# A change to a kernel

A Trainium2 kernel in raw Bass for eight cores. Each change is traced through the code before it is run; then its result is given, and at the end why.

## The inputs

From the reference program:

~~~python
D_MODEL = 1024
BATCH = 8
SEQ = 2048
DEPTH = 2
DEC_BATCH = 128
DEC_SEQ = 4
PAST_LEN = 16384
PAGE_SIZE = 128
EXPAND = 2
D_MIX = EXPAND * D_MODEL
D_A = D_MIX // 2
D_B = D_MIX - D_A
N_HEADS_A = 8
HEAD_DIM_A = D_A // N_HEADS_A
N_HEADS_B = 8
CONV_A_W = 31
CONV_B_W = 3
D_IN = 3 * D_A + 4 * D_B
RMS_EPS = 1e-6
LN_EPS = 1e-5
kernel_name = "hybrid_conformer_shortconv_decode_step"
def setup_inputs(seed: int = 0) -> dict:
    key = jax.random.key(seed)
    ks = jax.random.split(key, 14)
    f32 = jnp.float32
    x_prompt = jax.random.normal(ks[0], (BATCH, SEQ, D_MODEL), f32)
    x_sample = jax.random.normal(ks[1], (DEC_BATCH, DEC_SEQ, D_MODEL), f32)
    state_conv_a = 0.5 * jax.random.normal(ks[2], (DEPTH, DEC_BATCH, CONV_A_W - 1, D_A), f32)
    state_conv_b = 0.5 * jax.random.normal(ks[3], (DEPTH, DEC_BATCH, CONV_B_W - 1, D_B), f32)
    norm_g = 1.0 + 0.02 * jax.random.normal(ks[4], (DEPTH, D_MODEL), f32)
    w_in = jax.random.normal(ks[5], (DEPTH, D_MODEL, D_IN), f32) * D_MODEL ** -0.5
    conv_a_w = jax.random.normal(ks[6], (DEPTH, CONV_A_W, D_A), f32) * CONV_A_W ** -0.5
    conv_a_b = 0.01 * jax.random.normal(ks[7], (DEPTH, D_A), f32)
    ln_a_g = 1.0 + 0.02 * jax.random.normal(ks[8], (DEPTH, D_A), f32)
    ln_a_b = 0.01 * jax.random.normal(ks[9], (DEPTH, D_A), f32)
    conv_b_w = jax.random.normal(ks[10], (DEPTH, CONV_B_W, D_B), f32) * CONV_B_W ** -0.5
    w_out = jax.random.normal(ks[11], (DEPTH, D_MIX, D_MODEL), f32) * D_MIX ** -0.5
    final_g = 1.0 + 0.02 * jax.random.normal(ks[12], (D_MODEL,), f32)
    return {"x_prompt": x_prompt, "x_sample": x_sample,
            "state_conv_a": state_conv_a, "state_conv_b": state_conv_b,
            "norm_g": norm_g, "w_in": w_in, "conv_a_w": conv_a_w, "conv_a_b": conv_a_b,
            "ln_a_g": ln_a_g, "ln_a_b": ln_a_b, "conv_b_w": conv_b_w, "w_out": w_out,
            "final_g": final_g}
~~~

## The kernel

This version passes the check below. Parts that the changes do not touch are left out, as marked.

~~~python
from contextlib import ExitStack
import numpy as np
import concourse.bass as bass
import concourse.mybir as mybir
from concourse.bass_utils import run_bass_kernel_spmd
F32 = mybir.dt.float32
BF16 = mybir.dt.bfloat16
AF = mybir.ActivationFunctionType
ALU = mybir.AluOpType
N_CORES = 8
D = 1024
DEPTH = 2
SEQ = 2048
NS = 16
DS = 4
NSD = NS * DS
T = SEQ + NSD
KC = 8
WA = 31
WB = 3
RMS_EPS = 1e-6
LN_EPS = 1e-5
BLOCKS = [(0, 424), (424, 424), (848, 424), (1272, 424), (1696, 416)]
NB = len(BLOCKS)
BW = 424
NPL = SEQ - BLOCKS[-1][0]
NW = 10
HP = 16
HQ = NPL // 2
QN = SEQ // 2
UQ = HP + QN
UHN = (WA - 1) * NS
USW = NS * (WA - 1 + DS)
NM = 4
NT = 8
RW = BW + 4 * (NM - 1)
NR = 2
NSQ = 4
VHN = (WB - 1) * NS
VSW = NS * (WB - 1 + DS)
A, B = "A", "B"
class Rot:
    def __init__(self, ids):
        self.ids = list(ids)
        self.i = 0
    def next(self):
        v = self.ids[self.i % len(self.ids)]
        self.i += 1
        return v
def weight_order():
    order, at = [], {}
# ... lines 52 to 66 left out
W_ORDER, W_AT = weight_order()
def weight_user():
    user = {}
    for (kind, l, n), i in W_AT.items():
        if kind == A:
            for k, what in enumerate(("gate", "val", "z")):
                user[i + k] = (what, 8 * l + n, NB - 1)
        elif kind == B:
            for k, what in enumerate(("bz", "bg", "bc", "bh")):
                user[i + k] = (what, 8 * l + n, NB - 1)
        else:
            for k in range(4):
                user[i + k] = ("out", 4 * l + n, NB - 1, KC - 1)
    return user
W_USER = weight_user()
def plan():
    out = []
    th, tt, d2, ac, rr, banks = Rot(range(2)), Rot(range(2)), Rot(range(2)), Rot(range(2)), Rot(range(3)), Rot(range(8))
    w = {"loaded": 0, "dead": 0}
    def add(what, *key, at=None):
        out.append((what, key, at))
    def wload(n, gate=None):
        for _ in range(n):
            if w["loaded"] < len(W_ORDER) and w["loaded"] < w["dead"] + NW:
                add("wload", w["loaded"], at=gate)
                w["loaded"] += 1
    def wneed(i):
        wload(i - w["loaded"])
    def squares(n, b):
        for kp in range(4):
            add("sq", n, b, kp)
    def sums(n, b, bank):
        for kp in range(4):
            add("ss", n, b, kp, at=bank)
    def root(n, b):
        add("rr", n, b, at=rr.next())
    def stats(n, b, bank):
        squares(n, b)
        sums(n, b, bank)
        root(n, b)
    def apply(n, b, ks=range(KC)):
        for k in ks:
            add("ha", n, b, k)
    def final(b, ks, split=False):
        for k in ks:
            if split:
                add("fscale", b, k)
                add("fmul", b, k)
            else:
                add("fin", b, k)
            if k % 2:
                add("ystore", b, k // 2)
    def norm(n, b, ks):
        if n < DEPTH:
            apply(n, b, ks)
        else:
            final(b, ks)
    def conv(h, p, bk):
        for half in range(2):
            add("conv", h, p, half, at=bk[half])
        for half in range(2):
            add("cast", h, p, half, at=bk[half])
    bd = {}
    def mean(h, b, bank):
        add("mean", h, b, at=bank)
        add("d2", h, b, at=(bank, d2.next()))
        bd[h, b] = bank
    def var(h, b, bank):
        add("var", h, b, at=bank)
    def rstd(h, b, bank):
        add("rstd", h, b, at=(bank, 2 if b == NB - 1 else b % 2))
    tt_of = {}
    def norm_tt(h, b):
        tt_of[h, b] = tt.next()
        add("tt", h, b, at=(bd[h, b], tt_of[h, b]))
    def silu(h, b):
        add("silu", h, b, at=tt_of[h, b])
    def y(h, b):
        add("y", h, b, at=tt_of[h, b])
    th_of = {}
    def tanh(h, b, bank):
        th_of[h, b] = th.next()
        add("tanh", h, b, at=(bank, th_of[h, b]))
    def glu(h, b, bank):
        add("u", h, b, at=(bank, th_of[h, b]))
        add("copy", h, b)
    def pipe(at, b, cur, prev, prev2):
        tail = cur is None and b == 3
        if at == 0 and tail:
            var(prev, 4, 7)
            rstd(prev, 4, 7)
        if at == 1:
            if b == 3 and prev is not None and not tail:
                var(prev, 4, 7)
            if b == 1 and prev is not None:
                bk = (1, 7) if cur is not None else (6, 7)
                for i in range(2):
                    var(prev, 2 + i, bk[i])
                for i in range(2):
                    rstd(prev, 2 + i, bk[i])
            if b == 4 and cur is not None:
                for i in range(2):
                    var(cur, i, 2 + i)
                for i in range(2):
                    rstd(cur, i, 2 + i)
                if prev is not None:
                    rstd(prev, 4, 7)
            if b == 3 and cur is not None:
                conv(cur, 0, (4, 5))
            if b == 0 and prev is not None:
                conv(prev, 1, (4, 5))
            if b == 2 and prev is not None:
                conv(prev, 2, (6, 7))
            if b == 0 and prev is not None and prev != 0:
                y(prev, 0)
                y(prev, 1)
            if b == 2 and prev is not None:
                y(prev, 2)
                y(prev, 3)
            if b == 4 and cur is None:
                y(prev, 4)
        if at == 2:
            if b == 0 and prev is not None:
                mean(prev, 2, 4)
            if b == 2 and prev is not None:
                mean(prev, 4, 6)
            if b == 3 and cur is not None:
                mean(cur, 0, 4)
            if b == 1 and prev is not None:
                norm_tt(prev, 2)
                norm_tt(prev, 3)
            if b == 4 and cur is not None:
                norm_tt(cur, 0)
                norm_tt(cur, 1)
            if tail:
                norm_tt(prev, 4)
        if at == 3:
            if b == 0 and prev is not None:
                mean(prev, 3, 5)
            if b == 3 and cur is not None:
                mean(cur, 1, 5)
            if b == 0 and prev2 is not None:
                y(prev2, 4)
            if b == 1 and prev is not None:
                silu(prev, 2)
                silu(prev, 3)
            if b == 4 and cur is not None:
                silu(cur, 0)
                silu(cur, 1)
            if tail:
                silu(prev, 4)
    def late_single(b, prev2):
        if b == 0 and prev2 is not None:
            norm_tt(prev2, 4)
            silu(prev2, 4)
    def out_block(o, b, next_bank, hook=None):
        for m in range(KC):
            bk = next_bank()
            add("out", o, b, m, at=bk)
            add("add", o, b, m, at=bk)
            if hook is not None:
                hook(m)
    def samples(h):
        j = h % 8
        w["dead"] += 3
        if j == 7:
            wload(1)
        add("samp", h, 0)
        wload(1 if j == 7 else 2)
        add("samp", h, 1)
        if j < 7:
            add("hista", h + 1)
    step_banks = ((2, 3, 1), (0, 2, 3), (1, 0, 2), (3, 1, 2), (0, 1, 0))
    def first_head():
        wneed(3)
        bk = [((0, 1, 2), (3, 4, 5))[b % 2] for b in range(NB - 1)]
        def gate(b):
            add("gate", 0, b, at=bk[b][0])
        def value_z(b):
            add("val", 0, b, at=bk[b][1])
            add("z", 0, b, at=bk[b][2])
        def evac(b):
            tanh(0, b, bk[b][0])
            glu(0, b, bk[b][1])
            add("sz", 0, b, at=bk[b][2])
        stats(0, 0, 6)
        add("cw_a", 0)
        add("cw_b")
        add("bias", at=7)
        add("cbias", at=7)
        apply(0, 0)
        gate(0)
        stats(0, 1, 7)
        apply(0, 1)
        value_z(0)
        stats(0, 2, 6)
        apply(0, 2)
        gate(1)
        value_z(1)
        evac(0)
        evac(1)
        add("cmat16")
        add("prep", 0)
        stats(0, 3, 7)
        apply(0, 3)
        gate(2)
        value_z(2)
        stats(0, 4, 6)
        evac(2)
        apply(0, 4, range(4))
        gate(3)
        value_z(3)
        add("hista", 0)
        evac(3)
        wload(1, gate=("u", 0, 3))
        sg, sv, sz = step_banks[4]
        conv(0, 0, (6, 7))
        apply(0, 4, range(4, 8))
        add("hist", 0)
        add("gate", 0, 4, at=sg)
        tanh(0, 4, sg)
        mean(0, 0, 6)
        add("val", 0, 4, at=sv)
        glu(0, 4, sv)
        mean(0, 1, 7)
        add("z", 0, 4, at=sz)
        add("sz", 0, 4, at=sz)
        var(0, 0, 4)
        var(0, 1, 5)
        rstd(0, 0, 4)
        rstd(0, 1, 5)
        add("prep", 1)
        samples(0)
    def a_step(h, b, cur, prev, prev2):
        l, j = divmod(h, 8)
        sg, sv, sz = step_banks[b]
        def extra(at):
            if h == 1 and b == 0:
                if at == 0:
                    norm_tt(0, 0)
                    norm_tt(0, 1)
                elif at == 1:
                    silu(0, 0)
                    silu(0, 1)
                elif at == 2:
                    y(0, 0)
                    y(0, 1)
            if h == 8:
                if b < 3 and at == 2:
                    apply(1, b + 2)
                if b == 0 and at == 1:
                    squares(1, 4)
                elif b == 0 and at == 3:
                    sums(1, 4, 6)
                    root(1, 4)
        pipe(0, b, cur, prev, prev2)
        extra(0)
        add("gate", h, b, at=sg)
        tanh(h, b, sg)
        pipe(1, b, cur, prev, prev2)
        late_single(b, prev2)
        extra(1)
        add("val", h, b, at=sv)
        glu(h, b, sv)
        pipe(2, b, cur, prev, prev2)
        extra(2)
        add("z", h, b, at=sz)
        add("sz", h, b, at=sz)
        pipe(3, b, cur, prev, prev2)
        extra(3)
        if b == NB - 1:
            samples(h)
        elif b == 2:
            wload((0, 2, 3, 3, 2, 3, 3, 3)[j], gate=("u", h, 2))
    pend = []
    def taps(h, b, acc):
        add("taps", h, b, at=acc)
    def flush():
        while pend:
            h, b = pend.pop(0)
            acc = ac.next()
            taps(h, b, acc)
            add("yb", h, b, at=acc)
    def b_step(h, b, first, mid=None):
        l, j = divmod(h, 8)
        last = b == NB - 1
        prev = 8 * l + 7
        if first:
            bz, bg, bc, bh = ((2, 3, 0, 1), (0, 1, 2, 3), (0, 1, 2, 3), (2, 3, 0, 1), (0, 1, 2, 3))[b]
            pipe(0, b, None, prev, prev - 1)
        else:
            bz, bg = banks.next(), banks.next()
        add("bz", h, b, at=bz)
        if b == 2:
            add("bhist", h)
        if first:
            pipe(1, b, None, prev, prev - 1)
        add("szb", h, b, at=bz)
        if first:
            late_single(b, prev - 1)
        add("bg", h, b, at=bg)
        add("gbz", h, b, at=bg)
        if first:
            pipe(2, b, None, prev, prev - 1)
        if pend and pend[0][1] % 2:
            flush()
        if not first:
            bc = banks.next()
        slot = th.next()
        add("bc", h, b, at=bc)
        add("cg", h, b, at=(bc, slot))
        if mid is not None:
            mid()
        if not first:
            bh = banks.next()
        add("bh", h, b, at=bh)
        if first:
            pipe(3, b, None, prev, prev - 1)
        add("v", h, b, at=(bh, slot))
        if not first:
            flush()
        pend.append((h, b))
        if last and not first:
            flush()
    add("consts")
    wload(1)
    wload(2, gate=("x", 0, 3))
    add("um")
    wload(2)
    b0_rot = ((2, 3, 6, 7, 0, 1), (0, 1, 4, 5, 6, 7, 2, 3), (0, 1, 4, 5, 2, 3), (2, 3, 4, 5, 0, 1), (0, 1, 4, 5, 6, 7, 2, 3))
    out_rot = ((0, 2, 3, 1), (1, 0, 2, 1, 0, 2, 3, 2), (3, 1, 0, 2), (0, 3, 2, 1), (2, 3, 1, 2, 3, 1, 0, 3))
    for l in range(DEPTH):
        for j in range(8):
            h = 8 * l + j
            if h == 0:
                first_head()
                continue
            prev = h - 1 if j else None
            prev2 = h - 2 if j > 1 else None
            wneed(W_AT[A, l, j] + (7 if j == 4 else 3))
            for b in range(NB):
                a_step(h, b, h, prev, prev2)
                if j == 4 and b >= 1:
                    out_block(4 * l, b - 1, Rot(out_rot[b]).next)
                if j == 5 and b == 0:
                    out_block(4 * l, NB - 1, Rot(out_rot[b]).next)
                    w["dead"] += 4
                if b == 0 and j == 0:
                    add("hista", h)
                if b == 3:
                    add("hist", h)
                    if j + 1 < 8:
                        add("prep", h + 1)
        if l == 0:
            add("histb")
        for j in range(8):
            h = 8 * l + j
            o = {0: 1, 3: 2, 7: 3}.get(j)
            wneed(W_AT[B, l, j] + (8 if o else 4))
            if j == 6 and l + 1 < DEPTH:
                add("prep", 8)
            if l == 0 and j == 1:
                add("cw_a", 1)
            if l == 0 and j in (1, 4):
                add("oacopy", j // 4)
            n = l + 1
            end = n == DEPTH
            def out_norm(b):
                if j == 7 and b == 1:
                    stats(n, 0, banks.next())
                def hook(m):
                    if j != 7 or b == 0:
                        return
                    if b == 1 and m >= 4:
                        norm(n, 0, [2 * m - 8, 2 * m - 7])
                    elif b in (2, 3) and m == 1:
                        stats(n, b - 1, banks.next())
                        if end:
                            final(b - 1, range(4), True)
                    elif b == 4 and m == 0:
                        squares(n, 3)
                        if end:
                            final(2, range(4, KC), True)
                    elif b == 4 and m == 4:
                        sums(n, 3, banks.next())
                        root(n, 3)
                        if end:
                            final(3, range(4), True)
                out_block(4 * l + o, b, banks.next, hook)
                if j == 7 and b == 3 and end:
                    final(1, range(4, KC))
                elif j == 7 and b == 4:
                    norm(n, 3 if end else 1, range(4 if end else 0, KC))
            for b in range(NB):
                if j == 0:
                    b_step(h, b, True)
                    if b == NB - 1:
                        w["dead"] += 4
                    wload(4)
                    out_block(4 * l + o, b, Rot(b0_rot[b]).next)
                    if b == 1:
                        add("astore", l)
                    if b % 2:
                        hp, bp = pend.pop(0)
                        acc = ac.next()
                        taps(hp, bp, acc)
                        add("yb", hp, bp, at=acc)
                    elif b == NB - 1:
                        flush()
                else:
                    b_step(h, b, False, (lambda: out_norm(b - 2)) if o and b >= 2 else None)
                    if b == NB - 1:
                        w["dead"] += 4
                    wload(4)
            if j == 7:
                add("bstore", l)
            if o and j:
                out_norm(NB - 2)
                out_norm(NB - 1)
            if o:
                w["dead"] += 4
    stats(DEPTH, NB - 1, banks.next())
    final(NB - 1, range(KC))
    return out
PLAN = plan()
SIGNALS = {"taps": lambda h, b: 7 if b == NB - 1 else 3, "rr": lambda n, b: 2, "rstd": lambda h, b: 2,
           "samp": lambda h, half: 6,
           "u": lambda h, b: 4 if b == NB - 1 else 1, "v": lambda h, b: 4 if b == NB - 1 else 1}
def counts():
    table, total = {}, {}
    for what, key, _ in PLAN:
        total[what] = total.get(what, 0) + SIGNALS.get(what, lambda *k: 1)(*key)
        table[(what, *key)] = total[what]
    return table
COUNT = counts()
RR_SLOT = {key: at for what, key, at in PLAN if what == "rr"}
RR_BANK = {(key[0], key[1]): at for what, key, at in PLAN if what == "ss"}
D2_SLOT = {key: at[1] for what, key, at in PLAN if what == "d2"}
class Once:
    def __init__(self, engine):
        self.engine = engine
        self.seen = {}
    def wait_ge(self, sem, value):
        if self.seen.get(sem.num, 0) < value:
            self.engine.wait_ge(sem, value)
            self.seen[sem.num] = value
def build_nc():
    nc = bass.Bass("TRN2", target_bir_lowering=False)
    es = ExitStack()
    def din(name, shape, dt=F32):
        return nc.dram_tensor(name, list(shape), dt, kind="ExternalInput").ap()
    def dout(name, shape, dt=F32):
        return nc.dram_tensor(name, list(shape), dt, kind="ExternalOutput").ap()
# ... lines 520 to 536 left out
    def sb(name, shape, dt):
        return es.enter_context(nc.sbuf_tensor(name, list(shape), dt))
# ... lines 539 to 543 left out
    usam = sb("usam", [128, USW], BF16)
    rep = sb("rep", [128, NR, NT, RW], BF16)
    wsl = sb("wsl", [128, NW, 1024], BF16)
    wc = sb("wc", [128, 2, NM * NT, 32], BF16)
# ... lines 548 to 570 left out
    psum = es.enter_context(nc.psum_tensor("ps", [128, 8, 512], F32))
    stage_sem = {what: es.enter_context(nc.semaphore("s_" + what)) for what in dict.fromkeys(s[0] for s in PLAN)}
    def dma_sem(name):
        return es.enter_context(nc.semaphore("d_" + name))
    x_in = [[dma_sem(f"x{b}_{q}") for q in range(4)] for b in range(NB)]
    w_in = [dma_sem(f"w{i}") for i in range(NW)]
    hista_in = [dma_sem(f"hista{i}") for i in range(2)]
    rep_in = [dma_sem(f"rep{i}") for i in range(NR)]
    vecs_in, cmat_in, cwa_in, cwb_in, histb_in, um_in = [dma_sem(n) for n in ("vecs", "cmat", "cwa", "cwb", "histb", "um")]
    y_out = [dma_sem(f"y{q}") for q in range(4)]
    a_out, b_out, copy_out = dma_sem("a_out"), dma_sem("b_out"), dma_sem("copy_out")
    def done(what, *key, less=0):
        return stage_sem[what], COUNT[(what, *key)] - less
    def weight(i):
        return w_in[i % NW], 16 * (i // NW + 1)
    def copied(h, p):
        n = 3 * h + p
        return rep_in[n % NR], 128 * (n // NR + 1)
    def bank(i, n):
        return psum[:, i, 0:n]
    def sz_slot(h, b):
        return b if b < NB - 1 else NB - 1 + h % 2
    def cols(b):
        return BLOCKS[b]
    def bias_of(h):
        return cbias[:, h:h + 1]
    def finals(b):
        return [(f, b, k) for k in range(KC) for f in ("fin", "fmul") if (f, b, k) in COUNT]
    def tensor(e):
        pe = Once(e)
        emptied = {}
        def claim(bk):
            if bk in emptied:
                pe.wait_ge(*done(*emptied[bk]))
        def project(i, l, b, bk, what):
            c0, n = cols(b)
            slot = i % NW
            pe.wait_ge(*weight(i))
            claim(bk)
            for k in range(KC):
                pe.wait_ge(*done("ha", l, b, k))
                mm = e.matmul(bank(bk, n), lhsT=wsl[:, slot, k * 128:(k + 1) * 128], rhs=h_sb[:, k, c0:c0 + n],
                              start=(k == 0), stop=(k == KC - 1))
            mm.then_inc(stage_sem[what], 1)
        for what, key, at in PLAN:
# ... lines 616 to 627 left out
            elif what == "bias":
# ... lines 629 to 632 left out
                emptied[at] = ("cbias",)
            elif what in ("gate", "val", "z"):
                h, b = key
                l, j = divmod(h, 8)
                project(W_AT[A, l, j] + ("gate", "val", "z").index(what), l, b, at, what)
                emptied[at] = ({"gate": "tanh", "val": "u", "z": "sz"}[what], h, b)
            elif what in ("bz", "bg", "bc", "bh"):
                h, b = key
# ... lines 641 to 643 left out
            elif what == "conv":
                h, p, half = key
                n = HQ if p == 2 else BW
                pe.wait_ge(*done("prep", h))
                pe.wait_ge(*copied(h, p))
                claim(at)
                for m in range(NM):
                    for q in range(4):
                        t, off = 4 * half + q, 4 * (NM - 1 - m)
                        mm = e.matmul(psum[32 * q:32 * q + 32, at, 0:n], lhsT=wc[:, h % 2, NM * t + m, :],
                                      rhs=rep[:, (3 * h + p) % NR, t, off:off + n],
                                      start=(m == 0), stop=(m == NM - 1), tile_position=(0, 32 * q), skip_group_check=True)
                mm.then_inc(stage_sem["conv"], 1)
# ... lines 657 to 696 left out
    def scalar(e):
        act = Once(e)
        root_free, th_free, sz_free, d2_free = {}, {}, {}, {}
        for what, key, at in PLAN:
# ... lines 701 to 731 left out
            elif what == "rr":
# ... lines 733 to 740 left out
                root_free[at] = [("ha", n, b, KC - 1)] if n < DEPTH else finals(b)
            elif what == "tanh":
                h, b = key
                bk, slot = at
                n = cols(b)[1]
                act.wait_ge(*done("gate", h, b))
                if slot in th_free:
                    act.wait_ge(*done(*th_free[slot]))
                e.activation(out=th_t[:, slot, 0:n], in_=bank(bk, n), func=AF.Tanh, scale=0.5).then_inc(stage_sem["tanh"], 1)
                th_free[slot] = ("u", h, b)
            elif what == "cg":
# ... lines 752 to 801 left out
    def vector(e):
        dve = Once(e)
        tt_free, acc_free = {}, {}
        for what, key, at in PLAN:
# ... lines 806 to 847 left out
                if h:
                    dve.wait_ge(*done("samp", h - 1, 1))
                e.tensor_scalar_mul(out=usam[:, 0:UHN], in0=hista[:, h % 2, 0:UHN], scalar1=2.0).then_inc(stage_sem["hist"], 1)
            elif what == "u":
                h, b = key
                bk, slot = at
                l, j = divmod(h, 8)
                n = cols(b)[1]
                q0 = HP + BW * (b // 2)
                dve.wait_ge(*done("tanh", h, b))
                dve.wait_ge(*done("val", h, b))
                if h:
                    for p in range(b // 2, min(b // 2 + 2, 3)):
                        dve.wait_ge(*copied(h - 1, p))
                if b < NB - 1:
                    e.scalar_tensor_tensor(out=ubuf[:, b % 2, q0:q0 + n], in0=th_t[:, slot, 0:n], scalar=1.0, in1=bank(bk, n),
                                           op0=ALU.add, op1=ALU.mult).then_inc(stage_sem["u"], 1)
                    continue
                hw = (WA - 1) // 2
                e.scalar_tensor_tensor(out=ubuf[:, :, q0:q0 + HQ], in0=th_t[:, slot, 0:NPL].rearrange("r (p q) -> r p q", p=2), scalar=1.0,
                                       in1=bank(bk, NPL).rearrange("r (p q) -> r p q", p=2),
                                       op0=ALU.add, op1=ALU.mult).then_inc(stage_sem["u"], 1)
                if h:
                    dve.wait_ge(*done("samp", h - 1, 1))
                e.scalar_tensor_tensor(out=usam[:, UHN:USW], in0=th_t[:, slot, NPL:n], scalar=1.0, in1=psum[:, bk, NPL:n],
                                       op0=ALU.add, op1=ALU.mult).then_inc(stage_sem["u"], 1)
                if l:
                    dve.wait_ge(b_out, 32 * l)
                e.scalar_tensor_tensor(out=oa_t[:, j, 0:hw], in0=th_t[:, slot, HQ - hw:HQ], scalar=1.0, in1=psum[:, bk, HQ - hw:HQ],
                                       op0=ALU.add, op1=ALU.mult).then_inc(stage_sem["u"], 1)
                e.scalar_tensor_tensor(out=oa_t[:, j, hw:], in0=th_t[:, slot, NPL - hw:n], scalar=1.0, in1=psum[:, bk, NPL - hw:n],
                                       op0=ALU.add, op1=ALU.mult).then_inc(stage_sem["u"], 1)
            elif what == "cast":
                h, p, half = key
                n = HQ if p == 2 else BW
                dve.wait_ge(*done("conv", h, p, half))
                if p:
                    dve.wait_ge(*done("mean", h, 2 * p - 1))
                elif h:
                    dve.wait_ge(*done("mean", h - 1, NB - 1))
                e.tensor_copy(cb[:, half, 0:n], bank(at, n)).then_inc(stage_sem["cast"], 1)
            elif what == "tt":
                h, b = key
                bk, slot = at
                n = cols(b)[1]
                dve.wait_ge(*done("cbias"))
                dve.wait_ge(*done("rstd", h, b))
                if slot in tt_free:
                    dve.wait_ge(*done(*tt_free[slot]))
                rs = 2 if b == NB - 1 else b % 2
                e.scalar_tensor_tensor(out=tt_t[:, slot, 0:n], in0=bank(bk, n), scalar=bias_of(h), in1=rstd_t[:, rs, 0:n],
                                       op0=ALU.add, op1=ALU.mult).then_inc(stage_sem["tt"], 1)
                tt_free[slot] = ("y", h, b)
            elif what == "y":
                h, b = key
                l, j = divmod(h, 8)
                c0, n = cols(b)
                dve.wait_ge(*done("silu", h, b))
                dve.wait_ge(*done("sz", h, b))
                o = 4 * l + j // 4
                if o:
                    dve.wait_ge(*done("out", o - 1, b, KC - 1))
                e.tensor_tensor(out=y_sb[:, j % 4, c0:c0 + n], in0=tt_t[:, at, 0:n], in1=sz_t[:, sz_slot(h, b), 0:n],
                                op=ALU.mult).then_inc(stage_sem["y"], 1)
            elif what == "add":
                o, b, m = key
                c0, n = cols(b)
                dve.wait_ge(*done("out", o, b, m))
                e.tensor_tensor(out=x_sb[:, m, c0:c0 + n], in0=x_sb[:, m, c0:c0 + n], in1=bank(at, n), op=ALU.add).then_inc(stage_sem["add"], 1)
            elif what == "astore":
                l, = key
                dve.wait_ge(*done("u", 8 * l + 7, NB - 1))
                e.tensor_scalar_mul(out=oa_t[:], in0=oa_t[:], scalar1=0.5).then_inc(stage_sem["astore"], 1)
            elif what == "bhist":
                h, = key
                dve.wait_ge(histb_in, 16)
                if h:
                    dve.wait_ge(*done("taps", h - 1, NB - 1))
                e.tensor_copy(vsam[:, 0:VHN], histb[:, h // 8, h % 8, :]).then_inc(stage_sem["bhist"], 1)
            elif what == "gbz":
                h, b = key
                n = cols(b)[1]
                slot = sz_slot(h, b)
                dve.wait_ge(*done("bg", h, b))
                dve.wait_ge(*done("szb", h, b))
                e.tensor_tensor(out=sz_t[:, slot, 0:n], in0=bank(at, n), in1=sz_t[:, slot, 0:n], op=ALU.mult).then_inc(stage_sem["gbz"], 1)
            elif what == "v":
                h, b = key
                bk, slot = at
                l, j = divmod(h, 8)
                n = cols(b)[1]
                q0 = HP + BW * (b // 2)
                dve.wait_ge(*done("bh", h, b))
                dve.wait_ge(*done("cg", h, b))
                if j == 0:
                    for p in range(b // 2, min(b // 2 + 2, 3)):
                        dve.wait_ge(*copied(8 * l + 7, p))
                if b < NB - 1:
                    e.tensor_tensor(out=ubuf[:, b % 2, q0:q0 + n], in0=bank(bk, n), in1=th_t[:, slot, 0:n], op=ALU.mult).then_inc(stage_sem["v"], 1)
                    continue
                e.tensor_tensor(out=ubuf[:, :, q0:q0 + HQ], in0=bank(bk, NPL).rearrange("r (p q) -> r p q", p=2),
                                in1=th_t[:, slot, 0:NPL].rearrange("r (p q) -> r p q", p=2), op=ALU.mult).then_inc(stage_sem["v"], 1)
                e.tensor_tensor(out=vsam[:, VHN:], in0=psum[:, bk, NPL:n], in1=th_t[:, slot, NPL:n], op=ALU.mult).then_inc(stage_sem["v"], 1)
                dve.wait_ge(a_out, 32 * (l + 1))
                e.tensor_tensor(out=ob_t[:, j, 0:1], in0=psum[:, bk, HQ - 1:HQ], in1=th_t[:, slot, HQ - 1:HQ], op=ALU.mult).then_inc(stage_sem["v"], 1)
                e.tensor_tensor(out=ob_t[:, j, 1:], in0=psum[:, bk, NPL - 1:n], in1=th_t[:, slot, NPL - 1:n], op=ALU.mult).then_inc(stage_sem["v"], 1)
            elif what == "taps":
                h, b = key
                l, j = divmod(h, 8)
                n = cols(b)[1]
                q0 = HP + BW * (b // 2)
                ac = acc[:, at, :]
                def tap(out, v, k, step):
                    wcol = cw_b[:, l, j, k:k + 1]
                    if k == 0:
                        ins = e.tensor_scalar_mul(out=out, in0=v, scalar1=wcol)
                    else:
                        dve.wait_ge(*done("taps", h, b, less=SIGNALS["taps"](h, b) - step))
                        ins = e.scalar_tensor_tensor(out=out, in0=v, scalar=wcol, in1=out, op0=ALU.mult, op1=ALU.add)
                    ins.then_inc(stage_sem["taps"], 1)
                dve.wait_ge(cwb_in, 16)
                if at in acc_free:
                    dve.wait_ge(*done(*acc_free[at]))
                acc_free[at] = ("yb", h, b)
                dve.wait_ge(*done("v", h, b, less=3 if b == NB - 1 else 0))
                if b == NB - 1:
                    a3 = ac[:, 0:NPL].rearrange("r (p q) -> r p q", p=2)
                    tap(a3, ubuf[:, :, q0 - 1:q0 - 1 + HQ], 0, 0)
                    tap(a3, ubuf[:, :, q0:q0 + HQ], 2, 1)
                    tap(ac[:, 0:HQ], ubuf[:, 1, q0 - 1:q0 - 1 + HQ], 1, 2)
                    tap(ac[:, HQ:NPL], ubuf[:, 0, q0:q0 + HQ], 1, 3)
                    dve.wait_ge(*done("v", h, b, less=2))
                    dve.wait_ge(*done("bhist", h))
                    for k in range(WB):
                        tap(ac[:, NPL:n], vsam[:, NS * k:NS * k + NSD], k, 4 + k)
                else:
                    p = b % 2
                    o1 = q0 if p else q0 - 1
                    if p == 0:
                        dve.wait_ge(*done("v", h, b + 1))
                    tap(ac[:, 0:n], ubuf[:, p, q0 - 1:q0 - 1 + n], 0, 0)
                    tap(ac[:, 0:n], ubuf[:, 1 - p, o1:o1 + n], 1, 1)
                    tap(ac[:, 0:n], ubuf[:, p, q0:q0 + n], 2, 2)
            elif what == "yb":
                h, b = key
                l, j = divmod(h, 8)
                c0, n = cols(b)
                dve.wait_ge(*done("taps", h, b))
                dve.wait_ge(*done("gbz", h, b))
                dve.wait_ge(*done("out", 4 * l + 1 + j // 4, b, KC - 1))
                e.tensor_tensor(out=y_sb[:, j % 4, c0:c0 + n], in0=acc[:, at, 0:n], in1=sz_t[:, sz_slot(h, b), 0:n],
                                op=ALU.mult).then_inc(stage_sem["yb"], 1)
    def gpsimd(e):
        pool = Once(e)
        for what, key, at in PLAN:
            if what == "wload":
                i, = key
                where, l, c = W_ORDER[i]
                if at is not None and at[0] == "x":
                    pool.wait_ge(x_in[at[1]][at[2]], 16)
                elif at is not None:
                    pool.wait_ge(*done(*at))
                if i >= NW:
                    pool.wait_ge(*done(*W_USER[i - NW]))
                e.dma_start(out=wsl[:, i % NW, :], in_=(w_in_r if where == "in" else w_out_r)[l, c]).then_inc(w_in[i % NW], 16)
            elif what == "um":
                pool.wait_ge(x_in[NB - 1][3], 16)
                e.dma_start(out=um[:], in_=um_d).then_inc(um_in, 16)
            elif what == "samp":
                h, half = key
                t0 = 32 * half
                u = usam[:, t0:t0 + 32]
                if half == 0:
                    pool.wait_ge(hista_in[h % 2], 16 * (h // 2 + 1))
                    pool.wait_ge(*done("hist", h))
                    pool.wait_ge(*done("u", h, NB - 1, less=2))
                    if h % 8 == 0:
                        pool.wait_ge(*done("ss", h // 8, NB - 1, 3))
                if half or h:
                    pool.wait_ge(*done("samp", h - 1 + half, 1 - half))
                e.tensor_tensor(
                    out=prod[:, :, :], in0=bass.AP(u.tensor, u.offset, [list(u.ap[0]), [NS, WA], [1, 32]]),
                    in1=hista[:, h % 2, UHN:UHN + WA].unsqueeze(2).broadcast_to([128, WA, 32]), op=ALU.mult).then_inc(stage_sem["samp"], 1)
                n = WA
                step = 1
                while n > 2:
                    m = (n + 1) // 2
                    pool.wait_ge(*done("samp", h, half, less=6 - step))
                    e.tensor_tensor(out=prod[:, 0:n - m, :], in0=prod[:, 0:n - m, :], in1=prod[:, m:n, :], op=ALU.add).then_inc(stage_sem["samp"], 1)
                    n = m
                    step += 1
                pool.wait_ge(*done("samp", h, half, less=1))
                if h and half == 0:
                    pool.wait_ge(*done("mean", h - 1, NB - 1))
                e.tensor_tensor(out=cbs[:, t0:t0 + 32], in0=prod[:, 0, :], in1=prod[:, 1, :], op=ALU.add).then_inc(stage_sem["samp"], 1)
            elif what == "fmul":
                b, k = key
                c0, n = cols(b)
                pool.wait_ge(*done("fscale", b, k))
                pool.wait_ge(*done("rr", DEPTH, b))
                slot = RR_SLOT[DEPTH, b]
                e.tensor_tensor(out=x_sb[:, k, c0:c0 + n], in0=x_sb[:, k, c0:c0 + n], in1=rstd_t[:, slot, 0:n], op=ALU.mult).then_inc(stage_sem["fmul"], 1)
    def sync(e):
        sp = Once(e)
        for b, (c0, n) in enumerate(BLOCKS):
            for q in range(4):
                e.dma_start(out=x_sb[:, 2 * q:2 * q + 2, c0:c0 + n], in_=xT[:, 2 * q:2 * q + 2, c0:c0 + n]).then_inc(x_in[b][q], 16)
        for what, key, at in PLAN:
            if what == "copy":
                h, b = key
                p, last = b // 2, b == NB - 1
                rn = (HQ if last else BW) + 4 * (NM - 1)
                q0 = BW * p
                slot = (3 * h + p) % NR
                sp.wait_ge(*done("u", h, b, less=3 if last else 0))
                if b % 2 == 0 and 3 * h + p >= NR:
                    hp, pp = divmod(3 * h + p - NR, 3)
                    sp.wait_ge(*done("conv", hp, pp, 1))
                for i in ((0, 1) if last else (b % 2,)):
                    for sh in range(4):
                        off = HP - 15 + q0 + sh
                        r0 = 64 * i + 16 * sh
                        e.dma_start(out=rep[r0:r0 + 16, slot, :, 0:rn], in_=ubuf[:, i, off:off + rn]).then_inc(rep_in[slot], 16)
            elif what == "hista":
                h, = key
                if h > 1:
                    sp.wait_ge(*done("samp", h - 2, 1))
                e.dma_start(out=hista[:, h % 2, :], in_=hist_a_d[:, h // 8, h % 8]).then_inc(hista_in[h % 2], 16)
            elif what == "astore":
                l, = key
                sp.wait_ge(*done("astore", l))
                e.dma_start(out=oa_p[:, l], in_=oa_t[:, :, 0:WA - 1]).then_inc(a_out, 16)
                e.dma_start(out=oa_new[:, l], in_=oa_t[:, :, WA - 1:]).then_inc(a_out, 16)
            elif what == "bstore":
                l, = key
                sp.wait_ge(*done("v", 8 * l + 7, NB - 1))
                e.dma_start(out=ob_p[:, l], in_=ob_t[:, :, 0:WB - 1]).then_inc(b_out, 16)
                e.dma_start(out=ob_new[:, l], in_=ob_t[:, :, WB - 1:]).then_inc(b_out, 16)
            elif what == "ystore":
                b, q = key
                c0, n = cols(b)
                for k in (2 * q, 2 * q + 1):
                    sp.wait_ge(*done("fmul" if ("fmul", b, k) in COUNT else "fin", b, k))
                e.dma_start(out=y_fm[:, 2 * q:2 * q + 2, c0:c0 + n], in_=x_sb[:, 2 * q:2 * q + 2, c0:c0 + n]).then_inc(y_out[q], 16)
        for q in range(4):
            sp.wait_ge(y_out[q], 16 * NB)
        sp.wait_ge(a_out, 32 * DEPTH)
        sp.wait_ge(b_out, 32 * DEPTH)
        sp.wait_ge(copy_out, 16 * DEPTH)
    block = es.enter_context(nc.Block())
    block.tensor(tensor)
    block.scalar(scalar)
    block.vector(vector)
    block.gpsimd(gpsimd)
    block.sync(sync)
    es.close()
    return nc
_NC_CACHE = {}
def _get_nc():
    if "nc" not in _NC_CACHE:
        _NC_CACHE["nc"] = build_nc()
    return _NC_CACHE["nc"]
def _prep_shared(norm_g, w_in, conv_a_w, conv_a_b, ln_a_g, ln_a_b, conv_b_w, w_out, final_g):
    f = np.float32
    w_in_r = np.ascontiguousarray(
        np.asarray(w_in, f).reshape(DEPTH, KC, 128, 56, 128).transpose(0, 3, 2, 1, 4)).reshape(DEPTH, 56, 128, 1024)
    w_out_r = np.ascontiguousarray(np.asarray(w_out, f).reshape(DEPTH, 16, 128, 1024))
    wa = np.asarray(conv_a_w, f).reshape(DEPTH, WA, 8, 16, NT)
    cw_a = np.zeros((2, 4, 16, DEPTH, 8, NT, NM, 2), f)
    for i in range(2):
        for sh in range(4):
            for m in range(NM):
                for p in range(2):
                    lag = 2 * (4 * m + 3 - sh) + p - i
                    if 0 <= lag < WA:
                        cw_a[i, sh, :, :, :, :, m, p] = wa[:, WA - 1 - lag].transpose(2, 0, 1, 3)
    cw_a = cw_a.reshape(128, DEPTH, 8, 2 * NM * NT)
    um = np.zeros((4, 16, 2, 2, 2, 128), f)
    eye = np.eye(128, dtype=f) - f(1.0 / 128)
    for h in range(2):
        for p in range(2):
            um[:, :, p, h, p, :] = eye.reshape(16, 2, 4, 128)[:, h].transpose(1, 0, 2)
    um = um.reshape(128, 4, 128)
    cw_b = np.ascontiguousarray(np.asarray(conv_b_w, f).reshape(DEPTH, WB, 8, 128).transpose(3, 0, 2, 1))
    def pv(v):
        return np.asarray(v, f).reshape(-1, 8, 128).transpose(2, 0, 1).reshape(128, -1)
    vecs = np.ascontiguousarray(np.concatenate(
        [pv(norm_g), pv(conv_a_b), pv(ln_a_g), pv(ln_a_b), pv(np.asarray(final_g, f)[None])], axis=1))
    cmat = np.zeros((128, 160), f)
    cmat[:, 0:128] = np.eye(128, dtype=f) - f(1.0 / 128)
    cmat[:, 128:160] = 0.5 * np.tile(np.repeat(np.eye(16, dtype=f), 2, axis=1), (8, 1))
    return dict(w_in_r=w_in_r, w_out_r=w_out_r, cw_a=cw_a, cw_b=cw_b, vecs=vecs, cmat=cmat, um=um)
def _token_order():
    order = []
    for b in range(0, NB, 2):
        c0 = BLOCKS[b][0]
        c1 = c0 + 2 * BW if b + 1 < NB else SEQ
        order += list(range(c0, c1, 2)) + list(range(c0 + 1, c1, 2))
    return np.asarray(order + list(range(SEQ, T)))
def kernel(x_prompt, x_sample, state_conv_a, state_conv_b, norm_g, w_in, conv_a_w, conv_a_b,
           ln_a_g, ln_a_b, conv_b_w, w_out, final_g):
    f = np.float32
    nc = _get_nc()
    shared = _prep_shared(norm_g, w_in, conv_a_w, conv_a_b, ln_a_g, ln_a_b, conv_b_w, w_out, final_g)
    x_prompt = np.asarray(x_prompt, f)
    x_sample = np.asarray(x_sample, f)
    state_conv_a = np.asarray(state_conv_a, f)
    state_conv_b = np.asarray(state_conv_b, f)
    in_maps = []
    order = _token_order()
    for c in range(N_CORES):
        xs = x_sample[NS * c:NS * (c + 1)].transpose(1, 0, 2).reshape(NS * DS, D)
        xt = np.concatenate([x_prompt[c], xs], axis=0)[order]
        xT = np.ascontiguousarray(xt.reshape(T, KC, 128).transpose(2, 1, 0))
        sa = state_conv_a[:, NS * c:NS * (c + 1)]
        sbb = state_conv_b[:, NS * c:NS * (c + 1)]
        hist_a = np.concatenate([
            sa.reshape(DEPTH, NS, WA - 1, 8, 128).transpose(4, 0, 3, 2, 1).reshape(128, DEPTH, 8, (WA - 1) * NS),
            np.asarray(conv_a_w, f).reshape(DEPTH, WA, 8, 128).transpose(3, 0, 2, 1)], axis=3)
        hist_b = np.ascontiguousarray(sbb.reshape(DEPTH, NS, WB - 1, 8, 128).transpose(4, 0, 3, 2, 1)).reshape(128, DEPTH, 8, (WB - 1) * NS)
        m = dict(shared)
# ... lines 1169 to 1195 left out
~~~

## The check

Each version is built for the chip and then run in the instruction-level simulator with its race detector on. The run must end, and the outputs must be finite and agree with the reference within bounds. A version can fail by a data race, a semaphore race, a deadlock, NaN or inf, wrong values, a read of memory that it has not written, or a refusal by the build. The simulator fills memory that was never written with NaN and refuses most reads of bytes that still belong to an earlier tile. The race detector takes semaphore waits and drains, with what follows from them, as order. Queue order serves between TensorE's matmuls and transposes, except in the row-tile case below; on another engine it does not order a compute instruction's write after an earlier compute instruction's read, whatever the distance. It also counts as data races, when nothing orders them, two engines on one PSUM bank and 32-partition quadrant, reads included; two matmuls from different row tiles of one tiling mode into one bank and quadrant; and two Pool instructions in which different Q7 cores both read or both write the same 16 partitions, the cores being counted from each operand's start partition. A wait on an engine's compute instruction covers its earlier compute instructions. Most reads of SBUF or PSUM bytes last written under another tensor's name are refused, padding included.

## Change 1, to the kernel above

~~~diff
--- before.py
+++ after.py
@@ -228,11 +228,12 @@
                 hook(m)
     def samples(h):
         j = h % 8
+        if j:
+            wload(3, gate=("tanh", h, 4))
         w["dead"] += 3
-        if j == 7:
-            wload(1)
         add("samp", h, 0)
-        wload(1 if j == 7 else 2)
+        if j in (0, 7):
+            wload(2)
         add("samp", h, 1)
         if j < 7:
             add("hista", h + 1)
@@ -337,7 +338,7 @@
         if b == NB - 1:
             samples(h)
         elif b == 2:
-            wload((0, 2, 3, 3, 2, 3, 3, 3)[j], gate=("u", h, 2))
+            wload(2, gate=("tanh", h, 2))
     pend = []
     def taps(h, b, acc):
         add("taps", h, b, at=acc)
~~~

### Trace

1. The hunks.
   - `samples`, first part: for `j` other than 0, a new `wload(3, gate=("tanh", h, 4))` stands before `w["dead"] += 3`. The `j == 7` load of one goes away.
   - `samples`, middle: the load between `samp` halves is now two, only for `j` 0 or 7.
   - `a_step`, `b == 2`: the per-head count becomes 2, and the gate changes from `u` to `tanh`.
   - Touched: the order and waits of weight DMAs on the Pool queue, slots `wsl[:, i % NW]`, and semaphores `w_in`. No shape, bank or compute operand changes.

2. `weight_order` is left out. The `wneed` arguments point to A0–A4 at 0, 3, 6, 9, 12, out 0 at 15, A5–A7 at 19, 22, 25, B0 at 28, out 1 at 32, and 72 a layer. The counts below use that reading.

3. Is a weight left unloaded when its user is planned? The cap is `w["loaded"] < w["dead"] + NW`.
   - Start: 5 loaded, then 6 in `first_head`. `samples(0)` sets dead to 3 and loads to 8, as before.
   - Head 1: `wneed(6)` holds; `b == 2` gives 10; `samples` gives 13 (cap 13); dead 6.
   - Head 2: needs 9; 15, then 16 at cap 16; dead 9.
   - Head 3: needs 12; 18, then 19 at cap 19; dead 12.
   - Head 4: `wneed(12 + 7)` needs 19 and has exactly 19. Then 21 and 22 at cap 22; dead 15.

4. Head 5 needs 22 and has 22, again no slack. After `out_block` for block 4, dead is 19; loads go to 24 and 27; dead 22.
   - Head 6: 29, 32; dead 25.
   - Head 7: 34, then 35 at cap 35; dead 28; the middle load gives 37.
   - B0 asks `wneed(36)`, so 37 suffices. The old counts also reach 37 here, so the B part's plan is unchanged.

5. Layer 1 enters with 78 loaded and dead 72. Head 8 formerly loaded 0 at `b == 2`; now it loads 78 and 79, reaching 80. `samples(8)` reaches 82. Heads 9 to 12 reach 85, 88, 91, 94; head 12 needs 91 and has it. Head 13 needs 94. Head 15 ends at 109, above the 108 that B0 needs. No weight is missing.

6. Could a DMA overwrite a slot still in use? The guard is `if i >= NW: pool.wait_ge(*done(*W_USER[i - NW]))`, independent of the gate. Weight 10 waits for `("gate", 0, 4)`; weight 15 for `z` of head 1; weight 25 for `("out", 0, 4, 7)`; weight 78 for `("out", 3, 4, 7)`. In `project` the increment sits on the last matmul, and the Trainium skill's TensorE page says matmuls complete in program order, so earlier reads are finished. The `out` matmul branch is left out; its signal and guard are not altered.

7. Can two loads share `w_in[i % NW]` ambiguously? Load i+10 starts only after its user finished, and that user passed `pe.wait_ge(*weight(i))` at `16 * (i // NW + 1)`. The earlier 16 increments have therefore landed. In DMA terms there is one transfer in flight per slot.

8. Does Pool block itself? New loads now precede `samp(h, 0)`. Their gate `tanh(h, 4)` needs `gate(h, 4)` and, through `th_free`, an older `u`. Within head h, `u(h, 3)` and `mean(h - 1, 4)` depend on work up to `samp(h - 1, 1)`, which is earlier on Pool. Neither needs `samp(h)`. Because the loads come before `dead += 3`, their users belong to head h-1 or earlier, or to a finished `out`. For `j == 7` weights 35 and 36 wait for `gate` and `val` of head 7, block 4; `samp(7, 0)` already waits for `u(7, 4)`, which waits for that `val`.

9. Head 4's last needed weight, 18, queues before `samp(3, 0)` and waits for `z(2, 4)`; head 5's weight 21 waits for `z(3, 4)`. Both precede their PE consumers. The gates on `tanh(h, 2)` similarly need nothing later on Pool. This closes the cycle question.

10. Was the removed `u(h, 2)` wait protecting something else? `samp` itself waits for `hista_in`, `hist`, `u(h, 4)` with `less=2`, the previous `samp`, and `mean(h - 1, 4)` before writing `cbs`. The `prod` tree keeps its step waits. Nothing leans on the old gate. Keys `("tanh", h, 2)` and `("tanh", h, 4)` are in `COUNT` for every A head.

11. No fault is found. The riskiest access is the earlier refill, such as weight 84 into slot 4, which follows `z(8, 4)` by the `W_USER` wait; the zero-slack `wneed` at heads 4 and 5 is met exactly. The forecast is a pass, with the hidden order as the residual doubt.

Verdict before the run: it passes the check (chance of passing: 92 in 100).

### Result

The version passed the check. It also gave the right result on a Trainium2 chip.

## Why change 1 passed

A near version failed with a semaphore race:

~~~text
SemaphoreRace: Pool (I-14688) waits for semaphore $186 d_rep1 >= 208, which can be met by SP (I-15461) (incremented it to 80), SP (I-15462) (incremented it to 96), SP (I-15463) (incremented it to 112), SP (I-15464) (incremented it to 128), SP (I-15478) (incremented it to 144), SP (I-15479) (incremented it to 160), SP (I-15480) (incremented it to 176), SP (I-15481) (incremented it to 192), SP (I-15483) (incremented it to 208) and also by SP (I-15461) (incremented it to 80), SP (I-15462) (incremented it to 96), SP (I-15463) (incremented it to 112), SP (I-15464) (incremented it to 128), SP (I-15481) (incremented it to 192), SP (I-15483) (incremented it to 208), SP (I-15484) (incremented it to 2 [cut]
~~~

From that version to this one:

~~~diff
--- before.py
+++ after.py
@@ -229,9 +229,9 @@
     def samples(h):
         j = h % 8
-        if h % 8:
-            wload(3, gate=("copied", h, 3))
+        if j:
+            wload(3, gate=("tanh", h, 4))
         w["dead"] += 3
         add("samp", h, 0)
-        if h % 8 in (0, 7):
+        if j in (0, 7):
             wload(2)
         add("samp", h, 1)
@@ -339,5 +339,5 @@
             samples(h)
         elif b == 2:
-            wload(2, gate=("copied", h, 1))
+            wload(2, gate=("tanh", h, 2))
     pend = []
     def taps(h, b, acc):
@@ -1007,7 +1007,4 @@
                 if at is not None and at[0] == "x":
                     pool.wait_ge(x_in[at[1]][at[2]], 16)
-                elif at is not None and at[0] == "copied":
-                    n = 3 * at[1] + at[2] // 2
-                    pool.wait_ge(rep_in[n % NR], 128 * (n // NR) + 80)
                 elif at is not None:
                     pool.wait_ge(*done(*at))
~~~

The change moves some weight refills, such as weight 84, earlier on the Pool queue and others, such as weight 16, later, so for the earlier ones an overwrite of a slot still being read was the easiest break. `pool.wait_ge(*done(*W_USER[i - NW]))` prevents it whatever the gate is: weight 84, for instance, waits for the `z` of head 8, block 4.

The other risk lies in the gate's own semaphore. The new gates take the ordinary branch `pool.wait_ge(*done(*at))` on the `tanh` count. In the printed code only the ScalarE activation raises that count, by one each time in queue order, so each value names one instruction.

The near version waited for `128 * (n // NR) + 80` on `rep_in`. `("copied", 1, 1)` gives n = 3, slot 1 and 128 + 80 = 208, which is the message's `d_rep1 >= 208`. By the `copy` branch of `sync`, the eight SP copies of head 1 blocks 0 and 1 add 16 each above 128, and 80 is five of them. The message's second set includes I-15484, so different copies can supply the five.

The deciding rule comes from the message and from the Trainium skill's DMA page: DMAs in flight together on one semaphore finish in no fixed order, so only their full count identifies them. `copied` keeps to that with `128 * (n // NR + 1)`, and a slot's next copies wait for the `conv` that waited for that total.

The trace in hindsight. The forecast was right. Step 6 decided it by setting the `W_USER` wait apart from the gate; steps 8 and 9 closed the Pool cycle. Recounted, the load totals hold: 19 at head 4, 22 at head 5, 37 before B0, then 78, 80, 82 and 109 in layer 1.

Step 10 checked that the `tanh` keys exist but did not ask whether increments other than the intended ones could meet that wait, which is the fault the near version shows.

Step 2's index map rests on the left-out `weight_order`, and step 6 on the left-out `out` branch. The simulator pass settles the doubt about hidden order for this build; the right chip result is a separate observation. No chip run of the near version is shown.

To carry over. When a queued DMA's pacing gate is moved to another semaphore, check that the awaited value can be met by only one set of increments: a partial count over several DMAs in flight cannot, while a count raised in order by one compute engine can. Then check that the slot-reuse wait stands apart from the gate.
